# A change to a kernel

A Trainium2 kernel in raw Bass. Each change is traced through the code before it is run; then its result is given, and at the end why.

## The inputs

From the reference program:

~~~python
D_MODEL = 1024
BATCH = 1
SEQ = 512
DEPTH = 2
DEC_BATCH = 1
DEC_SEQ = 32
PAST_LEN = 128
CHUNK = 64
N_PAIRS = DEPTH // 2
EPS = 1e-6
NEG_INF = -1e30
ROPE_THETA = 500000.0
HEAD_DIM = 64
ROT_DIM = HEAD_DIM // 4
Q_BLOCK = 128
POOL_WINDOWS = (2, 4, 8, 16)
POOL_GROUP = D_MODEL // 8
D_A = len(POOL_WINDOWS) * POOL_GROUP
POOL_STATE = max(POOL_WINDOWS) - 1
H_B = D_MODEL // 128
HKV_B = 2
GQA_B = H_B // HKV_B
WINDOW = 128
WIN_CHUNKS = WINDOW // CHUNK
D_B = H_B * HEAD_DIM
D_EVEN_IN = D_A + D_B + 2 * HKV_B * HEAD_DIM
H_C = 4
DK_C = 64
DV_C = 128
GATE_RANK = 16
GATE_NORM = 16.0
D_CQK = H_C * DK_C
D_C = H_C * DV_C
H_D = 4
HD_D = 64
D_D = H_D * 2 * HD_D
D_ODD_IN = 2 * D_CQK + 2 * D_C + GATE_RANK + 3 * D_D
D_FF = 2816
CONV_W = 3
kernel_name = 'hybrid_streaming_encoder_step'
_drawn_inputs = setup_inputs
def setup_inputs(seed: int = 0) -> dict:
    key = jax.random.key(seed)
    ks = iter(list(jax.random.split(key, 32)))
    def nrm(shape, scale):
        return scale * jax.random.normal(next(ks), shape, jnp.float32)
    def gain(shape):
        return 1.0 + 0.05 * jax.random.normal(next(ks), shape, jnp.float32)
    swa_rows = min(WINDOW, PAST_LEN)
    return {
        'x_prompt': nrm((BATCH, SEQ, D_MODEL), 1.0),
        'x_sample': nrm((DEC_BATCH, DEC_SEQ, D_MODEL), 1.0),
        'cache_pool': nrm((N_PAIRS, DEC_BATCH, POOL_STATE, D_A), 1.0),
        'cache_swa_k': nrm((N_PAIRS, DEC_BATCH, swa_rows, HKV_B, HEAD_DIM), 1.0),
        'cache_swa_v': nrm((N_PAIRS, DEC_BATCH, swa_rows, HKV_B, HEAD_DIM), 1.0),
        'state_gla': nrm((N_PAIRS, DEC_BATCH, H_C, DK_C, DV_C), 0.5),
        'cache_diff_k': nrm((N_PAIRS, DEC_BATCH, PAST_LEN, H_D, 2, HD_D), 1.0),
        'cache_diff_v': nrm((N_PAIRS, DEC_BATCH, PAST_LEN, H_D, 2 * HD_D), 1.0),
        'cache_ffn_conv': nrm((DEPTH, DEC_BATCH, CONV_W - 1, D_FF), 1.0),
        'norm_mix_w': gain((DEPTH, D_MODEL)),
        'norm_ffn_w': gain((DEPTH, D_MODEL)),
        'final_norm_w': gain((D_MODEL,)),
        'even_w_in': nrm((N_PAIRS, D_MODEL, D_EVEN_IN), D_MODEL ** -0.5),
        'pool_w': nrm((N_PAIRS, len(POOL_WINDOWS), POOL_GROUP, POOL_GROUP), POOL_GROUP ** -0.5),
        'pool_scale': gain((N_PAIRS, D_A)),
        'swa_sinks': nrm((N_PAIRS, H_B), 1.0),
        'even_w_out': nrm((N_PAIRS, D_A + D_B, D_MODEL), (D_A + D_B) ** -0.5),
        'odd_w_in': nrm((N_PAIRS, D_MODEL, D_ODD_IN), D_MODEL ** -0.5),
        'gla_w_gate2': nrm((N_PAIRS, GATE_RANK, D_CQK), GATE_RANK ** -0.5),
        'gla_b_gate': nrm((N_PAIRS, D_CQK), 0.1),
        'gla_norm_w': gain((N_PAIRS, DV_C)),
        'diff_lambda': nrm((N_PAIRS, 4, HD_D), 0.1),
        'diff_norm_w': gain((N_PAIRS, 2 * HD_D)),
        'odd_w_out': nrm((N_PAIRS, D_C + D_D, D_MODEL), (D_C + D_D) ** -0.5),
        'ffn_w_up': nrm((DEPTH, D_MODEL, 2 * D_FF), D_MODEL ** -0.5),
        'ffn_conv_w': nrm((DEPTH, CONV_W, D_FF), 0.5),
        'ffn_conv_b': nrm((DEPTH, D_FF), 0.02),
        'ffn_w_down': nrm((DEPTH, D_FF, D_MODEL), D_FF ** -0.5),
    }
def setup_inputs(seed=0):
    import zlib
    import numpy as np
    out = dict(_drawn_inputs(seed))
    spreads = {}
    factors = {'swa_sinks': 8.0, 'gla_norm_w': 3.62, 'diff_norm_w': 3.914, 'ffn_conv_b': 3.719}
    for name, (base, spread) in spreads.items():
        noise = np.random.default_rng([zlib.crc32(name.encode()), seed]).standard_normal(out[name].shape)
        drawn = base * np.exp(spread * noise) if base else spread * noise
        out[name] = jnp.asarray(drawn.astype(out[name].dtype))
    for name, factor in factors.items():
        out[name] = (out[name] * factor).astype(out[name].dtype)
    return out
~~~

## The kernel

This version passes the check below. Parts that the changes do not touch are left out, as marked.

~~~python
import math
from contextlib import ExitStack
import concourse.bass as bass
import numpy as np
from concourse import mybir
F32 = mybir.dt.float32
F32R = mybir.dt.float32r
BF16 = mybir.dt.bfloat16
ALU = mybir.AluOpType
ACT = mybir.ActivationFunctionType
AX = mybir.AxisListType
P = 128
D, SEQ, SMP, PAST = 1024, 512, 32, 128
T = SEQ + SMP
HALF = T // 2
KC = D // P
FF = 2816
FC = FF // P
CHUNK = 64
EPS = 1e-6
NEG = -1e30
LAMBDA_INIT = 0.8 - 0.6 * math.exp(-0.3 * 1)
POOL_W = (2, 4, 8, 16)
PS = 15
UE = PS + SEQ + PS + SMP
GE = 2 + SEQ + 2 + SMP
CO = SEQ + 2 + SMP
KEYS = SEQ + PAST + SMP
THETA, ROT = 500000.0, 16
EVEN_IN, ODD_IN, OUT, UP, DOWN_PARTS = 10, 25, 8, 2 * FC, 3
DOWN = KC * DOWN_PARTS
DOWN_ORDER = [(0, 0), (0, 1), (1, 0), (1, 1), (0, 2), (1, 2)]
S_EVEN_OUT = EVEN_IN
S_UP = [EVEN_IN + OUT, 0]
S_DOWN = [S_UP[0] + UP, 0]
S_ODD_IN = S_DOWN[0] + DOWN
S_ODD_OUT = S_ODD_IN + ODD_IN
S_UP[1] = S_ODD_OUT + OUT
S_DOWN[1] = S_UP[1] + UP
NSLAB = S_DOWN[1] + DOWN
RING, RAW = 4, 2
COLS = {}
_at = 0
for _name, _n in (("ident", 128), ("ones", 128), ("causal", 128), ("norm", 5 * KC), ("conv_w", 2 * FC * 3),
                  ("conv_b", 2 * FC), ("conv_past", 2 * FC * 2), ("pool_scale", 4), ("sinks", 8),
                  ("b_gate", 2), ("gla_norm", 1), ("diff_norm", 1), ("eps", 1), ("inv_count", 64)):
    COLS[_name] = (_at, _at + _n)
    _at += _n
NCONST = _at
ODD_CHUNKS = ["cr"] + ["cq"] * 2 + ["ck"] * 2 + ["cv"] * 4 + ["dv", "dk"] * 4 + ["dq"] * 4
ODD_PROJ = len(ODD_CHUNKS)
V_KW0, V_ALL = 4, 7
T_STATES = [2, 4, 6, 8, 9]
X_ODD = 3 * KC
NEVEN, NODD, NOUT = 5, 4, 23
PARTNER = [(k + 8) % 16 if k < 16 else k for k in range(32)]
EXP_LN_SET = 6
GLA_SLOT0 = 10
VECTOR_LAST, POOL_LAST = [0, 2, 4, 6, 7], [1, 3, 5]
TILES = [(t * P, P if t < 4 else SMP) for t in range(5)]
def build(nc, io):
    ctx = ExitStack()
    with ctx:
        base = 16512
        top = [base]
        def at(name, shape, dt, offset):
            return nc.alloc_sbuf_tensor_at(name, shape, dt, offset=offset)
        def sb(name, shape, dt=F32):
            size = int(np.prod(shape[1:])) * (2 if dt == BF16 else 4)
            size = (size + 31) // 32 * 32
            t = at(name, shape, dt, top[0])
            top[0] += size
            return t
        x = sb("x", [P, KC, T])
        h_at = top[0]
        h_hi = sb("h_hi", [P, KC, T], F32R)
        h_lo_at = top[0]
        h_lo = sb("h_lo", [P, KC, T], F32R)
        y_at = top[0]
        y_hi = sb("y_hi", [P, FC, T], F32R)
        y_lo_at = top[0]
        y_lo = sb("y_lo", [P, FC, T], F32R)
        w_hi = sb("w_hi", [P, RING, 1024], F32R)
        w_lo = sb("w_lo", [P, RING, 1024], F32R)
        w_raw = sb("w_raw", [P, RAW, 1024])
        sumsq = sb("sumsq", [P, T])
        rstd = sb("rstd", [P, T])
        sq_at = top[0]
        sq = sb("sq", [P, 2, T])
        ffn_at = top[0]
        gate = [sb(f"gate{p}", [P, GE]) for p in range(2)]
        conv = [sb(f"conv{p}", [P, CO]) for p in range(2)]
        consts = sb("consts", [P, NCONST])
        tails = sb("tails", [P, FC, 4])
        mask_q = sb("mask_q", [P, 2, P], BF16)
        mask_k = sb("mask_k", [P, CHUNK], BF16)
        small = sb("small", [P, 2, 24])
        elast = sb("elast", [P, 2, 9])
        lam = sb("lam", [P, 8])
        tick = sb("tick", [1, 1])
        dnorm = sb("dnorm", [P, 1])
        assert top[0] <= nc.sbuf_usable_end, (top[0], nc.sbuf_usable_end)
        def const(name, *shape):
            a, b = COLS[name]
            v = consts[:, a:b]
            if len(shape) == 2:
                v = v.rearrange("p (a b) -> p a b", a=shape[0])
            if len(shape) == 3:
                v = v.rearrange("p (a b c) -> p a b c", a=shape[0], b=shape[1])
            return v
        ident, ones, causal = const("ident"), const("ones"), const("causal")
        norm_w = const("norm", 5, KC)
        conv_w, conv_b, conv_past = const("conv_w", 2, FC, 3), const("conv_b", 2, FC), const("conv_past", 2, FC, 2)
        eps = const("eps")
        def region(prefix, start, end):
            here = [start]
            def take(name, shape):
                t = at(prefix + name, shape, F32, here[0])
                here[0] += (int(np.prod(shape[1:])) * 4 + 31) // 32 * 32
                assert here[0] <= end, name
                return t
            return take
        r1 = region("even_", y_at + 4 * T * 4, y_lo_at)
# ... lines 124 to 137 left out
        def sums(n):
            return KC * n - (KC - 1) if n else 0
# ... lines 140 to 178 left out
        psum = ctx.enter_context(nc.psum_tensor("psum", [P, 8, 512], F32))
        def pair(k):
            return psum[:, 2 * k:2 * k + 2, 0:HALF]
        def pieces(k):
            return [(psum[:, 2 * k, 0:HALF], 0, HALF),
                    (psum[:, 2 * k + 1, 0:SEQ - HALF], HALF, SEQ - HALF),
                    (psum[:, 2 * k + 1, SEQ - HALF:HALF], SEQ, SMP)]
        def halves(v):
            return v.rearrange("p (h t) -> p h t", h=2)
        def sem(name):
            return ctx.enter_context(nc.semaphore(name))
        in_x = [sem(f"in_x{c}") for c in range(KC)]
        in_const = sem("in_const")
        in_even, in_odd = sem("in_even"), sem("in_odd")
        in_w = [sem(f"in_w{r}") for r in range(RAW)]
        out_done = sem("out_done")
        ticks = sem("ticks")
        w_hi_done, w_ready = sem("w_hi_done"), sem("w_ready")
        slab_done, mid_done = sem("slab_done"), sem("mid_done")
        sum_ready = sem("sum_ready")
        turned, side_mm = sem("turned"), sem("side_mm")
        s_ready, p_turned, o_ready = sem("s_ready"), sem("p_turned"), sem("o_ready")
        att_ready, og_ready = sem("att_ready"), sem("og_ready")
        head_sum = sem("head_sum")
        act, vec = sem("act"), sem("vec")
        sq_ready, rms_ready, h_hi_done = sem("sq_ready"), sem("rms_ready"), sem("h_hi_done")
        evac = sem("evac")
        silu_in, gated = sem("silu_in"), sem("gated")
        gla_hi, gla_lo = sem("gla_hi"), sem("gla_lo")
        v_out = sem("v_out")
        e_ready, pT_out, y_hi_done = sem("e_ready"), sem("pT_out"), sem("y_hi_done")
        gate_l, decays = sem("gate_l"), sem("decays")
        gelu_ready, ffn_hi = sem("gelu_ready"), sem("ffn_hi")
        gate_out, val_out = sem("gate_out"), sem("val_out")
        hsq_ready, hrms_ready = sem("hsq_ready"), sem("hrms_ready")
        setup = sem("setup")
        sum_add, h_ready = sem("sum_add"), sem("h_ready")
        x_upd = sem("x_upd")
        rope_done, diff_ready = sem("rope_done"), sem("diff_ready")
        y_lo_done = sem("y_lo_done")
        negm, p_norm = sem("negm"), sem("p_norm")
        gate_z, cum_ready, gla_in = sem("gate_z"), sem("cum_ready"), sem("gla_in")
        att_out, st_ready = sem("att_out"), sem("st_ready")
        head_out = sem("head_out")
        og_read, head_y = sem("og_read"), sem("head_y")
        conv_ready, y_f, y_ready = sem("conv_ready"), sem("y_f"), sem("y_ready")
        lam_sum, lam_exp = sem("lam_sum"), sem("lam_exp")
        in_cache = sem("in_cache")
        y_out, y_out_pool = sem("y_out"), sem("y_out_pool")
        last_rstd, x_weighed = sem("last_rstd"), sem("x_weighed")
        EU = [(b, c) for b in range(5) for c in range(2)]
        OU = [(b, h) for b in range(5) for h in range(4)]
        EVEN_FILL = {0: 0, 1: 1, 2: 2, 4: 3, 6: 4, 8: 5, 9: 6}
        ODD_FILL = {-1: (0, 8), 0: (1, 2), 1: (1, 2), 2: (1, 1), 3: (1, 3), 4: (1, 3), 5: (1, 3), 6: (1, 3),
                    7: (1, 1), 8: (0, 1), 9: (0, 1)} | {u: (1, 1) for u in range(10, 20)}
        FILL_SIZE = [KC] * 4 + [4] * KC
        fill_at, fill_end, done, item = {}, {}, 0, 0
        for u in range(-1, 20):
            for place in range(2):
                count = ODD_FILL[u][place]
                fill_at[u, place] = (item, done, done + count)
                done += count
# ... lines 241 to 244 left out
        def even_block(b):
            if b == 4:
                return (SEQ, SMP), (SEQ, PAST + SMP), [("cache", P), (4, SMP)]
            lo = max(b - 1, 0)
            return (b * P, P), (lo * P, (b + 1 - lo) * P), [(t, P) for t in range(lo, b + 1)]
        def odd_block(b):
            if b == 4:
                return (SEQ, SMP), (SEQ, PAST + SMP), [("cache", P), (4, SMP)]
            return (b * P, P), (0, (b + 1) * P), [(t, P) for t in range(b + 1)]
        def s_even(u):
            b = u % 2
            return psum[:, 2 * b:2 * b + 2, :].rearrange("p c (h k) -> p (c h) k", h=2)
        class Order:
            def __init__(self, eng, own):
                self.eng, self.own, self.n = eng, own, {}
                self.last = None
            def __call__(self, ins, sem_=None):
                s = self.own if sem_ is None else sem_
                ins.then_inc(s, 1)
                self.n[s.name] = self.n.get(s.name, 0) + 1
                self.last = (s, self.n[s.name])
                return self.n[s.name]
            def wait(self):
                self.eng.wait_ge(*self.last)
        def in_acc(first, n):
            return 1 if first and n == 2 else 2 + n % 2
        def settle(eng):
            eng.wait_ge(in_const, 16)
        block = ctx.enter_context(nc.Block())
        @block.sync
        def _(sp):
            def load(s, r):
                sp.dma_start(w_raw[:, r], io["weights"][s]).then_inc(in_w[r], 16)
# ... lines 278 to 284 left out
            with sp.Fori(1, NSLAB // RING) as i:
                for k in range(RING):
                    sp.wait_ge(w_ready, RING * i + (k - RAW + 1))
                    load(RING * i + k, k % RAW)
            for s in range(NSLAB // RING * RING, NSLAB):
# ... lines 290 to 299 left out
        def _(pool):
            pool.memset(tick[:, :], 0.0).then_inc(ticks, 1)
            def split(i, k, first=False):
                s = RING * i + k
                pool.wait_ge(in_w[k % RAW], (RING // RAW) * 16 * i + 16 * (k // RAW + 1))
                if not first:
                    pool.wait_ge(ticks, 1)
                    pool.wait_ge(slab_done, s - RING + 1)
                    pool.tensor_tensor(tick[:, :], tick[:, :], tick[:, :], ALU.mult).then_inc(ticks, 1)
                pool.tensor_scalar(w_hi[:, k], w_raw[:, k % RAW], 1.0, 0.0, ALU.mult, ALU.add).then_inc(w_hi_done, 1)
                pool.wait_ge(w_hi_done, s + 1)
                pool.tensor_tensor(w_lo[:, k], w_raw[:, k % RAW], w_hi[:, k].bitcast(F32),
                                   ALU.subtract).then_inc(w_ready, 1)
            for k in range(RING):
                if k == 2:
                    pool.wait_ge(h_ready, KC)
                split(0, k, first=True)
            with pool.Fori(1, NSLAB // RING) as i:
                for k in range(RING):
                    split(i, k)
            for s in range(NSLAB // RING * RING, NSLAB):
                split(s // RING, s % RING)
            pool.wait_ge(x_weighed, len(POOL_LAST))
            pool.wait_ge(rms_ready, 5)
            for c in POOL_LAST:
                pool.tensor_tensor(x[:, c], x[:, c], rstd[:, :], ALU.mult).then_inc(y_out_pool, 1)
        @block.tensor
        def _(pe):
            def tiles(acc, s, pairs, first, last):
                for n, (kt, xh, xl) in enumerate(pairs):
                    wh = w_hi[:, s % RING, kt * P:(kt + 1) * P]
                    wl = w_lo[:, s % RING, kt * P:(kt + 1) * P]
                    for half in range(2):
                        cols = slice(half * HALF, (half + 1) * HALF)
                        out = psum[:, 2 * acc + half, 0:HALF]
                        pe.matmul(out, wh, xh[:, cols], start=first and n == 0, stop=False)
                        pe.matmul(out, wh, xl[:, cols], start=False, stop=False)
                        ins = pe.matmul(out, wl, xh[:, cols], start=False, stop=last and n == len(pairs) - 1)
                return ins
            def h_tiles(c0, c1):
                return [(c, h_hi[:, c], h_lo[:, c]) for c in range(c0, c1)]
            def total(n, acc):
                pe.wait_ge(sum_add, sums(n + 1))
                for half in range(2):
                    ins = pe.matmul(psum[:, 2 * acc + half, 0:HALF], ones, sumsq[:, half * HALF:(half + 1) * HALF],
                                    start=True, stop=True)
                ins.then_inc(sum_ready, 1)
            def in_projection(n_norm, s0, ev0, chunks, side):
                for n in range(chunks):
                    pe.wait_ge(w_ready, s0 + n + 1)
                    if n >= (2 if n_norm else 3):
                        pe.wait_ge(evac, ev0 + n - 1)
                    for c in range(KC):
                        if n == 0:
                            pe.wait_ge(h_ready, KC * n_norm + c + 1)
                        ins = tiles(in_acc(n_norm == 0, n), s0 + n, h_tiles(c, c + 1), c == 0, c == KC - 1)
                        if n_norm == 0 and n == 2 and c == 1:
                            total(n_norm, 0)
                    ins.then_inc(slab_done, 1)
                    if n_norm and n == 0:
                        total(n_norm, 0)
                    side(n)
            def out_chunk(s, m, acc, yh, yl, c0):
                pe.wait_ge(w_ready, s + 1)
                part = [(4 * (m % 2) + c, yh[:, c0 + c], yl[:, c0 + c]) for c in range(4)]
                tiles(acc, s, part, True, True).then_inc(slab_done if m % 2 else mid_done, 1)
            def ffn(layer, n_norm, upd0):
                s0, d0, f0 = S_UP[layer], S_DOWN[layer], FC * layer
                def up(i, k, fresh=False):
                    pe.wait_ge(w_ready, RING * i + (s0 + k + 1))
                    if not fresh:
                        pe.wait_ge(val_out if k % 2 else gate_out, 2 * i + (f0 + k // 2 - 1))
                    tiles(k, s0 + k, h_tiles(0, KC), True, True).then_inc(slab_done, 1)
                pe.wait_ge(w_ready, s0 + 2)
                for c in range(KC):
                    pe.wait_ge(h_ready, KC * n_norm + c + 1)
                    for k in range(2):
                        ins = tiles(k, s0 + k, h_tiles(c, c + 1), c == 0, c == KC - 1)
                        if c == KC - 1:
                            ins.then_inc(slab_done, 1)
                total(n_norm, 3)
                up(0, 2, fresh=True)
                pe.wait_ge(rms_ready, n_norm + 1)
                up(0, 3, fresh=True)
                with pe.Fori(1, FC // 2) as i:
                    for k in range(RING):
                        up(i, k)
                def down(i, q):
                    for at_, (half, part) in enumerate(DOWN_ORDER):
                        j, k = 2 * q + half, 2 * DOWN_PARTS * q + at_
                        pe.wait_ge(w_ready, 4 * DOWN_PARTS * i + (d0 + k + 1))
                        lo, hi = 8 * part, min(8 * part + 8, FC)
                        if part == 0:
                            pe.wait_ge(x_upd, 4 * i + (upd0 + j - 1))
                            if j < 2:
                                pe.wait_ge(val_out, f0 + FC - 1)
                        for f in range(lo, hi):
                            if j == 0:
                                pe.wait_ge(y_ready, f0 + f + 1)
                            ins = tiles(half, d0 + k, [(f - lo, y_hi[:, f], y_lo[:, f])], f == 0, f == FC - 1)
                        ins.then_inc(slab_done, 1)
                with pe.Fori(0, 2) as i:
                    for q in range(2):
                        down(i, q)
            pe.wait_ge(in_const, 16)
            pe.wait_ge(setup, 1)
            def pool_product(g, acc):
                pe.wait_ge(diff_ready, g if g else 4)
                for half in range(2):
                    ins = pe.matmul(psum[:, 2 * acc + half, 0:HALF], e_wpool[:, g],
                                    e_diff[:, g, half * HALF:(half + 1) * HALF], start=True, stop=True)
                ins.then_inc(side_mm, 1)
            def even_side(n):
                if n == 4:
                    pe.wait_ge(evac, 4)
                    pe.wait_ge(rms_ready, 1)
                    for t, (c, w) in enumerate(TILES):
                        ins = pe.transpose(psum[0:w, t // 4, (t % 4) * P:(t % 4 + 1) * P], e_vT[:, c:c + w], ident)
                    ins.then_inc(turned, 1)
                if 6 <= n < 9:
                    g = n - 5
                    if g == 1:
                        pe.wait_ge(in_even, 16 * NEVEN)
                    if g == 2:
# ... lines 424 to 428 left out
            def even_scores(u):
# ... lines 430 to 436 left out
                S = s_even(u)
# ... lines 438 to 467 left out
            def out_fill(s_out, m, upd0, ev):
                if m >= 1:
                    pe.wait_ge(x_upd, upd0 + m)
                elif s_out == S_EVEN_OUT:
                    pe.wait_ge(y_lo_done, 4)
                else:
                    pe.wait_ge(evac, ev)
                out_chunk(s_out + m // 2, m, 3, y_hi, y_lo, 0)
# ... lines 476 to 498 left out
            for m in range(KC):
                pe.wait_ge(x_upd, KC + m - 1)
                out_chunk(S_EVEN_OUT + 4 + m // 2, m, 2 + m % 2, h_hi, h_lo, 4)
            ffn(0, 1, 2 * KC)
            def turn(src, waits):
                for s, v in waits:
                    pe.wait_ge(s, v)
                for t, (c, w) in enumerate(TILES):
                    ins = pe.transpose(psum[0:w, t // 4, (t % 4) * P:(t % 4 + 1) * P], src[:, c:c + w], ident)
                ins.then_inc(turned, 1)
# ... lines 509 to 591 left out
            def odd_scores(u):
# ... lines 593 to 603 left out
                for c in (1, 0):
                    rows = slice(64 * c, 64 * c + 64)
                    S = psum[0:nq, 2 * (u % 2) + c, 0:nk]
# ... lines 607 to 612 left out
            def odd_values(u):
                b, h = OU[u]
                (_, nq), _, runs = odd_block(b)
                pe.wait_ge(pT_out, 10 + u + 1)
                if h == 0 and b >= 1:
                    pe.wait_ge(head_out, b)
                for kb, (t, kn) in enumerate(runs):
                    v = d_vc[0:kn, h * P:(h + 1) * P] if t == "cache" else o_dv[0:kn, t, h * P:(h + 1) * P]
                    ins = pe.matmul(psum[:, 4, h * nq:(h + 1) * nq], v, d_probsT[u % 2][0:kn, kb * nq:(kb + 1) * nq],
                                    start=kb == 0, stop=kb == len(runs) - 1)
                ins.then_inc(o_ready, 1)
            def odd_head_sums(b):
                nq = TILES[b][1]
                pe.wait_ge(hsq_ready, 5 + b + 1)
                pe.matmul(psum[:, 5, 0:4 * nq], ones, sq_h[:, 0:4 * nq], start=True, stop=True).then_inc(head_sum, 1)
            def gate_fill(e, k0, k1):
                s = S_ODD_IN + ODD_PROJ + e
                if k0 == 0:
                    pe.wait_ge(w_ready, s + 1)
                    pe.wait_ge(evac, EVEN_IN + ODD_PROJ + e if e else EVEN_IN + ODD_PROJ - 1)
                ins = tiles(3, s, h_tiles(k0, k1), k0 == 0, k1 == KC)
                if k1 == KC:
                    ins.then_inc(slab_done, 1)
            def gla_fill(m, c0, c1):
                s = S_ODD_OUT + m // 2
                if c0 == 0:
# ... lines 639 to 641 left out
                    else:
                        pe.wait_ge(x_upd, X_ODD + m)
                for c in range(c0, c1):
                    if m == 0:
# ... lines 646 to 649 left out
            def odd_fill(u, place):
                item, k0, k1 = fill_at[u, place]
                if item < 4:
                    gate_fill(item, k0, k1)
                else:
                    gla_fill(item - 4, k0, k1)
# ... lines 656 to 678 left out
            for m in range(KC):
                pe.wait_ge(x_upd, X_ODD + KC + m - 1)
                out_chunk(S_ODD_OUT + 4 + m // 2, m, 2 + m % 2, d_hi, d_lo, 0)
            ffn(1, 3, X_ODD + 2 * KC)
# ... lines 683 to 691 left out
        def _(ac):
            o = Order(ac, act)
            loop = [None]
            def square(c, n, i=None):
                if i is not None:
                    settle(ac)
                o(ac.activation(sq[:, c % 2], x[:, c] if i is None else x[:, 4 * i + c], ACT.Square), sq_ready)
            def norm_hi(c, n, i=None):
                ch = c if i is None else 4 * i + c
                if i is not None:
                    settle(ac)
                w = norm_w[:, n, c:c + 1] if i is None else norm_w[:, n, bass.ds(ch, 1)]
                ac.activation(h_hi[:, ch], x[:, ch], ACT.Copy, scale=w).then_inc(h_hi_done, 1)
            def rms(n, acc):
                if n:
                    load_tables(EXP_LN_SET)
                ac.wait_ge(sum_ready, n + 1)
                o(ac.activation(halves(rstd), pair(acc), ACT.Ln, bias=eps, scale=1.0 / D))
                o.wait()
                if n == 4:
                    o(ac.activation(pair(3), halves(rstd), ACT.Exp, scale=-0.5), last_rstd)
                    o.wait()
                o(ac.activation(rstd[:, :], rstd[:, :], ACT.Exp, scale=-0.5), rms_ready)
            def load_tables(which):
                nc.scalar.add_instruction(mybir.InstLoadActFuncSet(
                    name=nc.get_next_instruction_name(), engine=mybir.EngineType.Activation,
                    act_func_set_id=which, ins=[], outs=[]))
            def dma(dst, src, s):
                ac.dma_start(dst, src).then_inc(s, 16)
            def ffn(layer, n_norm, upd0):
                s0, d0, f0, g0 = S_UP[layer], S_DOWN[layer], FC * layer, sums(n_norm + 1)
                def chunk(i, p):
                    f = 2 * i + p
                    ac.wait_ge(conv_ready, 2 * i + (f0 + p + 1))
                    settle(ac)
                    ac.activation(conv[p][:, :], conv[p][:, :], ACT.Gelu_apprx_tanh,
                                  bias=conv_b[:, layer, f:f + 1] if isinstance(i, int) else
                                  conv_b[:, layer, bass.ds(f, 1)]).then_inc(gelu_ready, 1)
                    ac.wait_ge(y_f, 2 * i + (f0 + p + 1))
                    settle(ac)
                    ac.activation(y_hi[:, f], sq[:, p], ACT.Copy).then_inc(ffn_hi, 1)
                rms(n_norm, 3)
                with ac.Fori(0, FC // 2) as i:
                    for p in range(2):
                        chunk(i, p)
                with ac.Fori(0, 2) as i:
                    for j in range(4):
                        ac.wait_ge(x_upd, 4 * i + (upd0 + j + 1))
                        ac.wait_ge(sum_add, 4 * i + (g0 + j - 1))
                        if n_norm < 3:
                            norm_hi(j, n_norm + 1, i)
                        square(j, n_norm + 1, i)
            def out_norm(n, upd0, early):
                for m in range(KC):
                    ac.wait_ge(x_upd, upd0 + m + 1)
                    if m < early:
                        norm_hi(m, n)
                    ac.wait_ge(sum_add, sums(n) + m - 1)
                    square(m, n)
                for m in range(early, KC):
                    norm_hi(m, n)
# ... lines 753 to 764 left out
            rms(0, 0)
            def pooled(p, g, acc):
                ac.wait_ge(side_mm, p)
                ac.activation(halves(y_hi[:, g]), pair(acc), ACT.Copy,
                              scale=const("pool_scale")[:, g:g + 1]).then_inc(y_hi_done, 1)
# ... lines 770 to 783 left out
            def even_exp(u):
# ... lines 785 to 789 left out
                S = s_even(u)
# ... lines 791 to 797 left out
            def even_turned(u):
                b, _ = EU[u]
                (_, nq), _, runs = even_block(b)
                ac.wait_ge(p_turned, u + 1)
                if u >= 2:
                    ac.wait_ge(o_ready, u - 1)
                for kb, (_, kn) in enumerate(runs):
                    ins = ac.activation(probsT[u % 2][0:kn, kb, 0:4 * nq], psum[0:kn, 2 * (u % 2) + kb, 0:4 * nq],
                                        ACT.Copy)
                ins.then_inc(pT_out, 1)
# ... lines 808 to 827 left out
            ffn(0, 1, 2 * KC)
            ac.wait_ge(x_upd, 3 * KC)
            dma(o_wg[0:16, :], io["gate_w"], in_odd)
            dma(o_rope[:, :, :], io["rope"], in_odd)
# ... lines 832 to 835 left out
            def turned_out(dst, h, count):
                ac.wait_ge(turned, count)
                o(ac.activation(dst[:, 0:4, h * P:(h + 1) * P],
                                psum[:, 0, :].rearrange("p (t f) -> p t f", t=4), ACT.Copy))
                ac.activation(dst[0:SMP, 4, h * P:(h + 1) * P], psum[0:SMP, 1, 0:P], ACT.Copy).then_inc(v_out, 1)
# ... lines 841 to 894 left out
            def odd_exp(u):
                b, h = OU[u]
                (_, nq), (_, nk), _ = odd_block(b)
                sm = small[0:nq, u % 2]
                if u >= 2:
                    ac.wait_ge(p_turned, 10 + u - 1)
                ac.wait_ge(negm, 20 + u + 1)
                for c in (1, 0):
                    ac.activation(d_probs[u % 2][0:nq, c, 0:nk], psum[0:nq, 2 * (u % 2) + c, 0:nk],
                                  ACT.Exp, bias=sm[:, 4 + c:5 + c], scale=0.125,
                                  accum_out=sm[:, 8 + c:9 + c]).then_inc(e_ready, 1)
# ... lines 906 to 918 left out
            def head_squares(b):
                nq = TILES[b][1]
                ac.wait_ge(head_out, b + 1)
                ac.wait_ge(head_sum, 5 + b)
                ac.activation(sq_h[:, 0:4 * nq], head_t[:, 0:4 * nq], ACT.Square).then_inc(hsq_ready, 1)
            def head_rstd(b):
                nq = TILES[b][1]
                ac.wait_ge(head_sum, 5 + b + 1)
                o(ac.activation(r_h[:, 0:4 * nq], psum[:, 5, 0:4 * nq], ACT.Ln, bias=eps, scale=1.0 / P))
                o.wait()
                ac.activation(r_h[:, 0:4 * nq], r_h[:, 0:4 * nq], ACT.Exp, scale=-0.5).then_inc(hrms_ready, 1)
            def head_hi(b):
                q0, nq = TILES[b]
                ac.wait_ge(head_y, 5 + b + 1)
                ac.activation(d_hi[:, :, q0:q0 + nq], head_t[:, 0:4 * nq].rearrange("p (h q) -> p h q", h=4),
                              ACT.Copy).then_inc(y_hi_done, 1)
            def gate_silu(e):
                ac.wait_ge(evac, EVEN_IN + ODD_PROJ + e + 1)
                ac.activation(g_raw[:, e], g_raw[:, e], ACT.Silu).then_inc(silu_in, 1)
                load_tables(EXP_LN_SET)
            def gate_hi(e):
                ac.wait_ge(gated, e + 1)
                ac.activation(y_hi[:, e], o_og[:, e], ACT.Copy).then_inc(gla_hi, 1)
            odd_exp(0)
            odd_exp(1)
# ... lines 944 to 972 left out
        def _(ve):
            o = Order(ve, vec)
            def clear_sum(n):
                if n:
                    ve.wait_ge(sum_ready, n)
                o(ve.memset(sumsq[:, :], 0.0))
            def add_square(c, n, i=0):
                ve.wait_ge(sq_ready, 4 * i + (KC * n + c + 1))
                ve.tensor_tensor(sumsq[:, :], sumsq[:, :], sq[:, c % 2], ALU.add).then_inc(sum_add, 1)
            def norm_low(c, n, i=None):
                ch = c if i is None else 4 * i + c
                ve.wait_ge(h_hi_done, KC * n + c + 1 if i is None else 4 * i + (KC * n + c + 1))
                if i is not None:
                    settle(ve)
                w = norm_w[:, n, c:c + 1] if i is None else norm_w[:, n, bass.ds(ch, 1)]
                ve.scalar_tensor_tensor(h_lo[:, ch], x[:, ch], w, h_hi[:, ch].bitcast(F32),
                                        ALU.mult, ALU.subtract).then_inc(h_ready, 1)
            def inverse_rms(n):
                ve.wait_ge(rms_ready, n + 1)
            def grouped(dst, acc, gap):
                for src, c, w in pieces(acc):
                    at_ = c + gap + (gap if c >= SEQ else 0)
                    ins = ve.tensor_tensor(dst[:, at_:at_ + w], src, rstd[:, c:c + w], ALU.mult)
                return ins
            def add_out(slab, value, acc, m):
                ve.wait_ge(slab, value)
                ve.tensor_tensor(halves(x[:, m]), halves(x[:, m]), pair(acc), ALU.add).then_inc(x_upd, 1)
            def out_first(s0, m, mid0, upd0):
                if m >= 0:
                    add_out(slab_done if m % 2 else mid_done, (s0 if m % 2 else mid0) + m // 2 + 1, 3, m)
# ... lines 1003 to 1018 left out
            def ffn(layer, n_norm, upd0):
                s0, d0, f0 = S_UP[layer], S_DOWN[layer], FC * layer
                def chunk(i, p):
# ... lines 1022 to 1024 left out
                    def tap(j):
                        return conv_w[:, layer, one, j]
# ... lines 1027 to 1032 left out
                    settle(ve)
                    ve.tensor_copy(g[:, SEQ + 2:SEQ + 4].unsqueeze(1), conv_past[:, layer, one, :]).then_inc(vec, 1)
                    ve.tensor_copy(tails[:, one, 0:2], g[:, SEQ:SEQ + 2].unsqueeze(1)).then_inc(vec, 1)
                    ve.tensor_copy(tails[:, one, 2:4], g[:, GE - 2:GE].unsqueeze(1)).then_inc(vec, 1)
                    at_ = 10 * i + (vec0 + 5 * p)
                    ve.wait_ge(vec, at_ + 3)
                    ve.tensor_scalar(c[:, :], g[:, 0:CO], tap(0), None, ALU.mult).then_inc(vec, 1)
                    ve.wait_ge(vec, at_ + 4)
                    ve.scalar_tensor_tensor(c[:, :], g[:, 1:1 + CO], tap(1), c[:, :], ALU.mult, ALU.add)\
                        .then_inc(vec, 1)
                    ve.wait_ge(vec, at_ + 5)
                    ve.scalar_tensor_tensor(c[:, :], g[:, 2:2 + CO], tap(2), c[:, :], ALU.mult, ALU.add)\
                        .then_inc(conv_ready, 1)
                    ve.wait_ge(slab_done, 4 * i + (s0 + 2 * p + 2))
                    if layer or not (isinstance(i, int) and i == 0):
                        ve.wait_ge(y_ready, 2 * i + (f0 + p - 1))
                    ve.tensor_tensor(halves(sq[:, p]), pair(2 * p + 1), halves(rstd), ALU.mult).then_inc(val_out, 1)
                    ve.wait_ge(val_out, 2 * i + (f0 + p + 1))
                    ve.wait_ge(gelu_ready, 2 * i + (f0 + p + 1))
                    ve.tensor_tensor(sq[:, p, 0:SEQ], sq[:, p, 0:SEQ], c[:, 0:SEQ], ALU.mult)
                    ve.tensor_tensor(sq[:, p, SEQ:T], sq[:, p, SEQ:T], c[:, SEQ + 2:CO], ALU.mult).then_inc(y_f, 1)
                    ve.wait_ge(ffn_hi, 2 * i + (f0 + p + 1))
                    settle(ve)
                    ve.tensor_tensor(y_lo[:, f], sq[:, p], y_hi[:, f].bitcast(F32), ALU.subtract).then_inc(y_ready, 1)
                for p in range(2):
                    o(ve.memset(gate[p][:, 0:2], 0.0))
                ve.wait_ge(sum_add, sums(n_norm + 1))
                inverse_rms(n_norm)
                vec0 = o.n[vec.name]
                for p in range(2):
                    chunk(0, p)
                with ve.Fori(1, FC // 2) as i:
                    for p in range(2):
                        chunk(i, p)
                o.n[vec.name] += 5 * FC
                clear_sum(n_norm + 1)
                o.wait()
                def down(i, j):
                    ve.wait_ge(slab_done, 12 * i + (d0 + 6 * (j // 2) + 4 + j % 2 + 1))
                    ve.tensor_tensor(halves(x[:, 4 * i + j]), halves(x[:, 4 * i + j]), pair(j % 2),
                                     ALU.add).then_inc(x_upd, 1)
                    if n_norm < 3:
                        norm_low(j, n_norm + 1, i)
                    if n_norm < 3 or 4 * i + j < KC - 1:
                        ve.wait_ge(sum_add, 4 * i + (sums(n_norm + 1) + j))
                        add_square(j, n_norm + 1, i)
                if n_norm < 3:
                    with ve.Fori(0, 2) as i:
                        for j in range(4):
                            down(i, j)
                else:
                    for m in range(KC):
                        down(m // 4, m % 4)
            o(ve.memset(mask_q[:, :, :], 0.0))
            o(ve.memset(mask_k[:, :], 0.0))
            o.wait()
            for r in (0, 64):
                o(ve.memset(mask_q[r:r + 1, 0, 0:CHUNK], 1.0))
                o(ve.memset(mask_q[r:r + 1, 1, CHUNK:P], 1.0))
                o(ve.memset(mask_k[r:r + 1, :], NEG))
            o(ve.memset(e_u[:, :, 0:PS], 0.0))
            ve.nop().then_inc(setup, 1)
            for c in range(KC):
                norm_low(c, 0)
            ve.wait_ge(sq_ready, KC)
            o(ve.tensor_tensor(first_sq[:, 0:4], first_sq[:, 0:4], first_sq[:, 4:8], ALU.add))
            o.wait()
            o(ve.tensor_tensor(first_sq[:, 0:2], first_sq[:, 0:2], first_sq[:, 2:4], ALU.add))
            o.wait()
            ve.tensor_tensor(sumsq[:, :], first_sq[:, 0], first_sq[:, 1], ALU.add).then_inc(sum_add, 1)
            inverse_rms(0)
            def scale_rope(rope):
                for k in range(2):
                    o(ve.tensor_tensor(rope[:, k], rope[:, k], rstd[:, :], ALU.mult))
            def rotate(acc, z, swapped, rope, kT, qT_dst):
                o(ve.stream_shuffle(halves(swapped), pair(acc), PARTNER))
                o(ve.tensor_tensor(halves(z), pair(acc), halves(rope[:, 0]), ALU.mult), evac)
                o.wait()
                o(ve.tensor_tensor(swapped, swapped, rope[:, 1], ALU.mult))
                o.wait()
                if kT is None:
                    o(ve.tensor_tensor(qT_dst, z, swapped, ALU.add), rope_done)
                else:
                    o(ve.tensor_tensor(kT[:, 0:SEQ], z[:, 0:SEQ], swapped[:, 0:SEQ], ALU.add))
                    o(ve.tensor_tensor(kT[:, SEQ + PAST:KEYS], z[:, SEQ:T], swapped[:, SEQ:T], ALU.add), rope_done)
            def pool_windows(g):
# ... lines 1119 to 1135 left out
                o(ve.tensor_tensor(e_diff[:, g, 0:16], e_diff[:, g, 0:16], u[:, PS:PS + 16], ALU.subtract),
                  diff_ready)
            def pooled_low(p, g, acc):
                ve.wait_ge(y_hi_done, p)
                o(ve.scalar_tensor_tensor(halves(y_lo[:, g]), pair(acc), const("pool_scale")[:, g:g + 1],
                                          halves(y_hi[:, g]).bitcast(F32), ALU.mult, ALU.subtract), y_lo_done)
# ... lines 1142 to 1189 left out
            def even_low(b):
                (q0, nq), _, _ = even_block(b)
                ve.wait_ge(y_hi_done, 4 + b + 1)
                o(ve.tensor_tensor(h_lo[:, 4:8, q0:q0 + nq], psum[:, 4 + b % 2, 0:4 * nq].rearrange("p (j q) -> p j q", j=4),
                                   h_hi[:, 4:8, q0:q0 + nq].bitcast(F32), ALU.subtract), y_lo_done)
# ... lines 1195 to 1327 left out
            def odd_max(u):
                b, h = OU[u]
                (_, nq), (_, nk), _ = odd_block(b)
                sm = small[0:nq, u % 2]
                ve.wait_ge(s_ready, 20 + 2 * u + 2)
                o(ve.tensor_reduce(sm[:, 0:2], psum[0:nq, 2 * (u % 2):2 * (u % 2) + 2, 0:nk], AX.X, ALU.max))
                o.wait()
                o(ve.tensor_scalar(sm[:, 4:6], sm[:, 0:2], -0.125, None, ALU.mult), negm)
            def odd_normalise(u):
                b, h = OU[u]
                (_, nq), (_, nk), _ = odd_block(b)
                sm = small[0:nq, u % 2]
                p0, p1 = d_probs[u % 2][0:nq, 0, 0:nk], d_probs[u % 2][0:nq, 1, 0:nk]
                ve.wait_ge(e_ready, 20 + 2 * u + 2)
                o(ve.reciprocal(sm[:, 20:22], sm[:, 8:10]))
                o.wait()
                o(ve.tensor_scalar(p1, p1, sm[:, 21:22], lam[0:nq, 5:6], ALU.mult, ALU.mult))
                o.wait()
                o(ve.scalar_tensor_tensor(p0, p0, sm[:, 20:21], p1, ALU.mult, ALU.subtract), p_norm)
            def head_copy(b):
                nq = TILES[b][1]
                ve.wait_ge(o_ready, 10 + 4 * b + 4)
                if b:
                    ve.wait_ge(y_lo_done, 9 + b)
                o(ve.tensor_copy(head_t[:, 0:4 * nq], psum[:, 4, 0:4 * nq]), head_out)
            def head_scale(b):
                nq = TILES[b][1]
                ve.wait_ge(hrms_ready, 5 + b + 1)
                o(ve.scalar_tensor_tensor(head_t[:, 0:4 * nq], head_t[:, 0:4 * nq], dnorm[:, :], r_h[:, 0:4 * nq],
                                          ALU.mult, ALU.mult), head_y)
            def head_low(b):
                q0, nq = TILES[b]
                ve.wait_ge(y_hi_done, 9 + b + 1)
                o(ve.tensor_tensor(d_lo[:, :, q0:q0 + nq], head_t[:, 0:4 * nq].rearrange("p (h q) -> p h q", h=4),
                                   d_hi[:, :, q0:q0 + nq].bitcast(F32), ALU.subtract), y_lo_done)
            def gate_in(e):
                ve.wait_ge(slab_done, S_ODD_IN + ODD_PROJ + e + 1)
                o(ve.tensor_tensor(halves(g_raw[:, e]), pair(3), halves(rstd), ALU.mult), evac)
            def gate_mix(e):
                ve.wait_ge(silu_in, e + 1)
                o(ve.tensor_tensor(o_og[:, e], o_og[:, e], g_raw[:, e], ALU.mult), gated)
            def gate_low(e):
                ve.wait_ge(gla_hi, e + 1)
                o(ve.tensor_tensor(y_lo[:, e], o_og[:, e], y_hi[:, e].bitcast(F32), ALU.subtract), gla_lo)
# ... lines 1372 to 1410 left out
_INS = {"x": (P, KC, T), "weights": (NSLAB, P, 1024), "consts": (P, NCONST), "pool_w": (P, 4, P),
        "swa_v": (P, P), "rope": (P, 2, T), "swa_k": (P, P), "pool_past": (P, 4, PS), "gate_w": (16, 256),
        "lambda": (P, 256), "state": (P, 256), "diff_k": (P, 4, P), "diff_v": (P, 512)}
_OUTS = {"y": (P, KC * T), "pool_new": (P, 4, 2, PS), "swa_v_new": (2, P, P), "swa_k_new": (P, 2, P),
# ... lines 1415 to 1421 left out
    def columns(m):
        return m.reshape(m.shape[0] // P, P, m.shape[1] // P, P).transpose(2, 1, 0, 3)
# ... lines 1424 to 1426 left out
    def out_slabs(m, s):
        for half in range(2):
            t = m[512 * half:512 * (half + 1)].reshape(4, P, 4, 2, P)
            w[s + 4 * half:s + 4 * half + 4] = t.transpose(2, 1, 3, 0, 4).reshape(4, P, KC, P)
# ... lines 1431 to 1455 left out
    def put(name, v):
        c[:, COLS[name][0]:COLS[name][1]] = v
    def chunked(v):
        return v.reshape(-1, P).T
# ... lines 1460 to 1481 left out
    half = ROT // 2
# ... lines 1483 to 1505 left out
    def g(n):
        s = slice(0, SEQ) if n == 0 else slice(SEQ, T)
        return (pool[n], k[n], v[n], st[n], dk[s][None, None], dv[s][None, None], ffn[n])
    return tuple(np.ascontiguousarray(a) for a in (y[None, 0:SEQ], y[None, SEQ:T], *g(0), *g(1)))
def kernel(**inputs):
    import concourse.bacc as bacc
    from concourse.bass_utils import run_bass_kernel_spmd
    nc = bacc.Bacc("TRN2", target_bir_lowering=False, num_devices=1)
    arrays = lay_out(inputs)
    io = {n: nc.dram_tensor(f"in_{n}", s, F32, kind="ExternalInput").ap() for n, s in _INS.items()}
    io |= {n: nc.dram_tensor(f"out_{n}", s, F32, kind="ExternalOutput").ap() for n, s in _OUTS.items()}
    build(nc, io)
    r = run_bass_kernel_spmd(nc, [{f"in_{n}": arrays[n] for n in _INS}], core_ids=[0])
    return take_out({n: r.results[0][f"out_{n}"] for n in _OUTS})
~~~

## The check

Each version is built for the chip and then run in the instruction-level simulator with its race detector on. The run must end, and the outputs must be finite and agree with the reference within bounds. A version can fail by a data race, a semaphore race, a deadlock, NaN or inf, wrong values, a read of memory that it has not written, or a refusal by the build. The simulator fills memory that was never written with NaN and refuses most reads of bytes that still belong to an earlier tile.

## Change 1, to the kernel above

~~~diff
--- before.py
+++ after.py
@@ -13,6 +13,7 @@
 D, SEQ, SMP, PAST = 1024, 512, 32, 128
 T = SEQ + SMP
 HALF = T // 2
+ONE, TWO = 304, 240
 KC = D // P
 FF = 2816
 FC = FF // P
@@ -80,6 +81,7 @@
         y_hi = sb("y_hi", [P, FC, T], F32R)
         y_lo_at = top[0]
         y_lo = sb("y_lo", [P, FC, T], F32R)
+        y_both = at("y_both", [P, 2, FC, T], F32R, y_at)
         w_hi = sb("w_hi", [P, RING, 1024], F32R)
         w_lo = sb("w_lo", [P, RING, 1024], F32R)
         w_raw = sb("w_raw", [P, RAW, 1024])
@@ -213,7 +215,7 @@
         hsq_ready, hrms_ready = sem("hsq_ready"), sem("hrms_ready")
         setup = sem("setup")
         sum_add, h_ready = sem("sum_add"), sem("h_ready")
-        x_upd = sem("x_upd")
+        x_upd, x_low = sem("x_upd"), sem("x_low")
         rope_done, diff_ready = sem("rope_done"), sem("diff_ready")
         y_lo_done = sem("y_lo_done")
         negm, p_norm = sem("negm"), sem("p_norm")
@@ -336,6 +338,16 @@
                         pe.matmul(out, wh, xl[:, cols], start=False, stop=False)
                         ins = pe.matmul(out, wl, xh[:, cols], start=False, stop=last and n == len(pairs) - 1)
                 return ins
+            def tiles_apart(acc, s, kt, both, first, last):
+                wh = w_hi[:, s % RING, kt * P:(kt + 1) * P]
+                wl = w_lo[:, s % RING, kt * P:(kt + 1) * P]
+                one = psum[:, 2 * acc, 0:ONE]
+                two = psum[:, 2 * acc + 1, 0:2 * TWO].rearrange("p (h t) -> p h t", h=2)
+                pe.matmul(one, wh, both[:, 0, 0:ONE], start=first, stop=False)
+                pe.matmul(one, wh, both[:, 1, 0:ONE], start=False, stop=False)
+                pe.matmul(two, wh, both[:, :, ONE:T], start=first, stop=False)
+                pe.matmul(one, wl, both[:, 0, 0:ONE], start=False, stop=last)
+                return pe.matmul(two[:, 0], wl, both[:, 0, ONE:T], start=False, stop=last)
             def h_tiles(c0, c1):
                 return [(c, h_hi[:, c], h_lo[:, c]) for c in range(c0, c1)]
             def total(n, acc):
@@ -396,7 +408,7 @@
                         for f in range(lo, hi):
                             if j == 0:
                                 pe.wait_ge(y_ready, f0 + f + 1)
-                            ins = tiles(half, d0 + k, [(f - lo, y_hi[:, f], y_lo[:, f])], f == 0, f == FC - 1)
+                            ins = tiles_apart(half, d0 + k, f - lo, y_both[:, :, f], f == 0, f == FC - 1)
                         ins.then_inc(slab_done, 1)
                 with pe.Fori(0, 2) as i:
                     for q in range(2):
@@ -1069,7 +1081,12 @@
                 o.wait()
                 def down(i, j):
                     ve.wait_ge(slab_done, 12 * i + (d0 + 6 * (j // 2) + 4 + j % 2 + 1))
-                    ve.tensor_tensor(halves(x[:, 4 * i + j]), halves(x[:, 4 * i + j]), pair(j % 2),
+                    xm, acc = x[:, 4 * i + j], 2 * (j % 2)
+                    ve.tensor_tensor(xm[:, ONE:T], xm[:, ONE:T], psum[:, acc + 1, 0:TWO], ALU.add).then_inc(x_low, 1)
+                    ve.tensor_tensor(xm[:, 0:ONE], xm[:, 0:ONE], psum[:, acc, 0:ONE], ALU.add)
+                    ve.wait_ge(x_low, 4 * i + (KC * layer + j + 1))
+                    settle(ve)
+                    ve.tensor_tensor(xm[:, ONE:T], xm[:, ONE:T], psum[:, acc + 1, TWO:2 * TWO],
                                      ALU.add).then_inc(x_upd, 1)
                     if n_norm < 3:
                         norm_low(j, n_norm + 1, i)
~~~

### Trace

1. Diff, in order.
   - `ONE, TWO = 304, 240`: new column sizes, with T = 544.
   - `y_both`: an F32R view `[P, 2, FC, T]` at `y_at`.
   - `x_low`: a new semaphore beside `x_upd`.
   - `tiles_apart`: five matmuls into banks `2*acc` and `2*acc + 1`, reading `w_hi`, `w_lo` and `y_both`.
   - PE `down`: calls it with acc = `half` (0 or 1), so banks 0 to 3.
   - VectorE `down`: one add becomes three, using `x_low`, `settle` and `x_upd`.

2. Do the view's two planes coincide with the written tensors? `y_hi` takes 22 * 544 * 4 = 47872 bytes, which is 1496 * 32, so no padding is inserted. `y_lo_at` is `y_at + 47872`. Plane stride in `y_both` is 22 * 544 = 11968 elements, also 47872 bytes. Plane 0, chunk f is `y_hi[:, f]`; plane 1, chunk f is `y_lo[:, f]`. The end is that of `y_lo`, and `top` does not move, so space is unchanged.

3. Who writes those bytes before the read? Nobody writes under the name `y_both`. The bytes come from ScalarE's `ac.activation(y_hi[:, f], ...)`, then VectorE's `ve.tensor_tensor(y_lo[:, f], ...)`, which waits `ffn_hi` and increments `y_ready`. Both outputs are F32R, the view's dtype. PE waits `y_ready >= f0 + f + 1` when `j == 0`: in layer 0, f = 0 needs 1 and f = 21 needs 22; in layer 1, 23 and 44. Chunk f's two planes are complete then. Only chunk f is indexed in each plane, although the 3-D operand strides across others. For j = 1, part 0 and part 1 cover f = 0..15 after j = 0 has waited for those; part 2 follows (0, 2), which waited up to f = 21. But `j` is `2 * q + half` and q = 0 occurs in every trip of i, so the wait repeats harmlessly.

4. Are the operand shapes legal? `one` is 304 columns and its moving operand is `[P, 304]`. `two` is columns 0:480 of one bank, viewed as `[P, 2, 240]`; the moving operand is `[P, 2, 240]`, or 480 columns. Both stay under 512 and 2 KiB. The step 11968 is below 32768, the 16-bit failure named by the Trainium skill's SBUF page. Dim 0 is still the partition dimension. `two[:, 0]` is `[P, 240]`, against `both[:, 0, ONE:T]`, also 240.

5. Is the product complete? Columns 0:304 receive wh\*hi, wh\*lo and wl\*hi in `one`. Columns 304:544 receive wh\*hi and wl\*hi in `two[:, 0]`, and wh\*lo in `two[:, 1]`. The weight slice uses `kt = f - lo`, as before. VectorE adds psum 0:304, 0:240 and 240:480, so every term arrives once.

6. Do the start flags lose a partial sum? At f = 0 the first `one` matmul clears bank `2*acc`; the second has `start=False` and accumulates. The first `two` matmul clears bank `2*acc + 1` and writes all 480 columns, both halves in the same instruction. The next one into that bank is `two[:, 0]` with `start=False`, which adds. From f = 1 to 21 no start occurs. The Trainium skill's PSUM page makes clearing a whole-bank matter; here each bank has just one start per group, so neither half is erased.

7. Does `two[:, 1]` end without a stop? At f = 21 the stop goes to `one` and `two[:, 0]` only. The last write to `two[:, 1]` has `stop=False`. The PSUM page says the last flag has no observable effect on hardware, so its data is complete. Whether the builder or simulator keeps a stricter group state per column is not stated; in the bank as a whole the last matmul does carry stop. A small residual risk remains here.

8. Does the single increment cover all five matmuls? `ins` is the last one, `two[:, 0]`, and `slab_done` is attached to it at the end of each part. The TensorE page says matmuls complete in program order. VectorE waits `12*i + d0 + 6*(j//2) + 4 + j%2 + 1`: i = 0, j = 0 gives d0 + 5, the (0, 2) slab; j = 1 gives d0 + 6; i = 1, j = 3 gives d0 + 24. Each is the final part of its accumulator. During the j = 0 adds PE may work on banks 2 and 3, while VectorE reads banks 0 and 1.

9. Can PE reuse a bank before all three adds have read it? For part 0, PE waits `x_upd >= 4*i + upd0 + j - 1`, which means output j - 2 is done. `x_upd` is on the third add. The middle add carries no increment, but precedes it in VectorE's strict queue; the third's completion comes after it, the same form as the two `sq` multiplies ending in one `y_f`. For j = 2, output 0 must have finished, so banks 0 and 1 are free.

10. Is the repeated update of `xm[:, ONE:T]` ordered? The third add reads what the first wrote. The VectorE page warns that DRAIN alone does not make this safe. `x_low` closes it: layer 0 requires 1 for i = j = 0, 5 for i = 1, j = 0, and 8 at the end. Layer 1 requires 9 through 16. One increment occurs per `down`, only from VectorE, so no other increment can satisfy the wait. The middle add touches disjoint x columns and the other bank.

11. Do later readers of x see all pieces? ScalarE waits `x_upd` before `norm_hi` and `square`; `norm_low` waits `h_hi_done`, which follows that. In layer 1 `add_square` reads `sq`, not x. The count of `x_upd` remains one per output.

12. Are the VectorE adds legal? Each has one PSUM input and an fp32 SBUF input and output of equal shape, 240 or 304. In the loops `x[:, 4 * i + j]` carries a register and is sliced by constants; `settle(ve)` stands after the register-valued `x_low` wait. The first add follows its register-valued wait directly, the same position as the old add. `layer` is in scope from `ffn`.

13. Do wider columns damage other PSUM contents? Banks 0 to 3 held up-projections. For j < 2 PE waits `val_out >= f0 + 21`, so chunk 20's value (pair 1) and its earlier gate (pair 0) have been read. Chunk 21 uses pairs 2 and 3, which down never touches. `total(n_norm, 3)` is in banks 6 and 7. The parts of `chunk` left out do not alter this wait.

14. Weighing: arithmetic, bank clearing, slot reuse and counts all close. The riskiest new access is the third add on `xm[:, ONE:T]`, closed by `ve.wait_ge(x_low, 4 * i + (KC * layer + j + 1))`. What remains is builder treatment of the aliased F32R name and of the half without its own stop. A pass is expected.

Verdict before the run: it passes the check (chance of passing: 85 in 100).

### Result

The version read memory that it had not written, or went out of bounds.

~~~text
RuntimeError: Attempt to read data for sbuf tensor y_both_54 (id: 11) accessed memory that's potentially conflicting with
  - y_hi_52 (line 68, 
~~~

## Trying a fix

The message refuses a read of `y_both` because bytes in its range are held by `y_hi`; `y_both_54` (id 11) is the reader, `y_hi_52` the holder, whose place is given as line 68. The text is cut there. ScalarE fills `y_hi[:, f]`, VectorE fills `y_lo[:, f]`, and PE's `tiles_apart` then reads the same addresses as `y_both`. Step 3 noticed that nobody writes under that name, and the risk was only left over in step 14. The line at fault is `y_both = at(..., y_at)`: a third allocation that never owns a written byte. A repair has to put writers and reader on one tensor. Allocating `y_both` and making `y_hi` and `y_lo` its two planes does so for every user, and keeps the joint matmul. No other line of the change allocates an overlay.

~~~diff
--- before.py
+++ after.py
@@ -79,8 +79,7 @@
         h_lo = sb("h_lo", [P, KC, T], F32R)
         y_at = top[0]
-        y_hi = sb("y_hi", [P, FC, T], F32R)
-        y_lo_at = top[0]
-        y_lo = sb("y_lo", [P, FC, T], F32R)
-        y_both = at("y_both", [P, 2, FC, T], F32R, y_at)
+        y_both = sb("y_both", [P, 2, FC, T], F32R)
+        y_lo_at = y_at + FC * T * 4
+        y_hi, y_lo = y_both[:, 0], y_both[:, 1]
         w_hi = sb("w_hi", [P, RING, 1024], F32R)
         w_lo = sb("w_lo", [P, RING, 1024], F32R)
~~~

Writes through either plane now belong to `y_both`, so the joint read finds its own bytes. Space is unchanged: 95744 bytes, with `y_lo_at` still 47872 past `y_at`. New risk: `y_hi` and `y_lo` become access patterns, indexed again, sometimes by a register; `io["weights"][s]` is already indexed that way. Left-out uses might need a tensor handle, and the race detector might treat the strided two-plane read coarsely. A pass is likely. Chance of passing: 83 in 100.

The patched version passed the check.

The pass bears out that one allocation for writers and reader satisfies the check. It does not show a data fault: addresses, instructions and waits are the same as before, so the patch quiets the check only, and the patched version was not run on a chip. The change is kept whole. `tiles_apart` could instead read `y_hi` and `y_lo` directly, at the price of the joint operand. The risk feared in left-out uses did not show.

## Why change 1 failed

The deciding rule is the checker's, stated with the check: most reads of bytes that still belong to an earlier tile are refused. Equal addresses do not transfer ownership. Before the change, the `tiles` call read `y_hi[:, f]` and `y_lo[:, f]` under the names that were written.

A chip would see the same addresses, and PE waits for `y_ready >= f0 + f + 1`, which follows both writes. By the code only the checker objects.

The trace in hindsight. Step 3 went wrong. It wrote "Nobody writes under the name `y_both`", then closed the question on equal bytes, equal dtype and the `y_ready` wait. It assumed that the simulator identifies data by address. The check's wording should have been set against `y_both = at(..., y_at)` and the two writers; those lines are printed.

Step 2 proved that the planes coincide, which is correct but also establishes the overlap. Step 14 named "builder treatment of the aliased F32R name" only as a leftover and ranked the third add as the riskiest access. That ranking was false: every down-projection product reads through the alias.

To carry over. When a change lays a second SBUF allocation over live tensors to read them in one operand, check that the writers use that same allocation. For this checker, matching addresses and a correct semaphore wait are not enough; views of one tensor under the same wait are.
